# A change to a kernel

A Trainium2 kernel in raw Bass. Each change is traced through the code before it is run; then its result is given, and at the end why.

## The inputs

From the reference program:

~~~python
D_MODEL = 1024
BATCH = 1
SEQ = 512
DEPTH = 1
EPS = 1e-6
POOL_WINDOWS = (2, 4, 8, 16)
POOL_GROUPS = 4
POOL_WIDTH = D_MODEL // 2
POOL_GROUP_DIM = POOL_WIDTH // POOL_GROUPS
DN_HEADS = 8
DN_HEAD_DIM = 128
DN_WIDTH = DN_HEADS * DN_HEAD_DIM
CONV_WIDTH = 4
CHUNK = 64
PEER_HEADS = 8
N_KEYS = 128
N_EXPERTS = N_KEYS * N_KEYS
PEER_TOPK = 16
PEER_HALF = 128
PEER_QUERY_DIM = 2 * PEER_HALF
PEER_BLOCK = 64
SPLIT_POINTS = (
    POOL_WIDTH,
    POOL_WIDTH + 3 * DN_WIDTH,
    POOL_WIDTH + 4 * DN_WIDTH,
    POOL_WIDTH + 4 * DN_WIDTH + DN_HEADS,
    POOL_WIDTH + 4 * DN_WIDTH + 2 * DN_HEADS,
    POOL_WIDTH + 4 * DN_WIDTH + 2 * DN_HEADS + D_MODEL,
)
IN_COLS = POOL_WIDTH + 4 * DN_WIDTH + 2 * DN_HEADS + 2 * D_MODEL
SSD_HEADS = 16
SSD_HEAD_DIM = 64
SSD_INNER = SSD_HEADS * SSD_HEAD_DIM
SSD_GROUPS = 2
SSD_STATE = 128
SSD_CONV = 4
SSD_SCAN_CHUNK = CHUNK
CONV_DIM = SSD_INNER + 2 * SSD_GROUPS * SSD_STATE
SB_HEADS = 16
SB_HEAD_DIM = 64
SB_BLOCK = 128
def setup_inputs(seed=0):
    out = dict(first_inputs(seed))
    for name, value in second_inputs(seed + 1).items():
        if name != "x":
            out[name + "_2"] = value
    return out
def setup_inputs(seed=0):
    import zlib
    import numpy as np
    out = dict(_drawn_inputs(seed))
    spreads = {}
    factors = {'b_gate_2': 8.0, 'conv_b_2': 3.309}
    for name, (base, spread) in spreads.items():
        noise = np.random.default_rng([zlib.crc32(name.encode()), seed]).standard_normal(out[name].shape)
        drawn = base * np.exp(spread * noise) if base else spread * noise
        out[name] = __import__('jax').numpy.asarray(drawn.astype(out[name].dtype))
    for name, factor in factors.items():
        out[name] = (out[name] * factor).astype(out[name].dtype)
    return out
~~~

## The kernel

This version passes the check below. Parts that the changes do not touch are left out, as marked.

~~~python
from contextlib import ExitStack, contextmanager
import numpy as np
import concourse.bass as bass
from concourse import mybir
ALU = mybir.AluOpType
ACT = mybir.ActivationFunctionType
AX = mybir.AxisListType
F32 = mybir.dt.float32
F32R = mybir.dt.float32r
U32 = mybir.dt.uint32
P = 128
D = 1024
S = 512
DC = D // P
TT = S // P
EPS = 1e-6
RAW = 4
TILE = 1024
POOL_WINDOWS = (2, 4, 8, 16)
HEADS = 8
# ... lines 21 to 27 left out
N_MERGE = 32
N_OUT = 8
N_QUERY = 16
EARLY = 24
N_PEER = 2 * N_KEYS
N_PROJ2A = 20
N_SSD = 8
# ... lines 35 to 40 stand in the diff
def _col(name, n):
    COLS[name] = (sum(w for _, w in COLS.values()), n)
for _name, _n in (("mix_norm", 8), ("ffn_norm", 8), ("pre2", 8), ("pool_scale", 4), ("conv1", 24 * TAPS),
                  ("dn_norm", 1), ("conv2", 12 * TAPS), ("conv2_b", 12), ("ssd_norm", 8), ("gate2_b", 16),
                  ("d_skip", 8)):
# ... lines 46 to 49 left out
MISC, RAW_AT, SPLIT_AT, X_AT, R = 0, 6, 14, 22, 38
H_AT = R + 57
N_PAGES = R + 65
class Program:
    def __init__(self, nc, io):
        self.nc, self.io = nc, io
        self.base = 0
        self.total = io["stream"].shape[0]
        self.names = 0
        self.consts_end = 0
    def at(self, name, page, shape, dt=F32):
        self.names += 1
        assert page + int(np.prod(shape[1:])) * 4 / PAGE <= N_PAGES, (name, page, shape)
        return self.nc.alloc_sbuf_tensor_at(f"{name}_{self.names}", list(shape), dt,
                                            offset=SBUF_FROM + int(page * PAGE))
    def const(self, name, shape, dt=F32):
        at = self.consts_end
# ... lines 67 to 69 left out
    def banks(self, stack, n, name="bank"):
        self.names += 1
        return [stack.enter_context(self.nc.psum_tensor(f"{name}{b}_{self.names}", [P, 512], F32)) for b in range(n)]
    def sem(self, name):
        self.names += 1
        return self.nc.alloc_semaphore(f"{name}_{self.names}")
    def run(self, stage, *args, **kw):
        before = self.nc.snapshot_sems()
        result = stage(self, *args, **kw)
        self.nc.clear_and_free_semaphores(self.nc.allocated_since(before))
        self.nc.all_engine_barrier()
        return result
    def col(self, name, i=0):
        at = COLS[name][0] + i
# ... lines 84 to 88 left out
def place(t):
    k = t - PROJ2B_AT
    if 0 <= k < N_PROJ2B:
        return PROJ2B_AT + (k + DC) % N_PROJ2B
# ... lines 93 to 98 stand in the diff
        return t - N_CONV
    k = t - N_PROJ1
    if k < 2 * READY:
        return N_PROJ1 + 2 * k
# ... lines 103 to 110 stand in the diff
def stream_load(g, sp, n):
    base = g.base
    n = min(n, g.total - RAW - base)
    if n <= 0:
        return
    with steps(sp, 0, n, RAW) as i:
        for j in range(RAW):
            sp.wait_ge(g.high_split, i + (base + j + 1))
            sp.wait_ge(g.low_split, i + (base + j + 1))
            sp.dma_start(g.raw[:, j, :], g.io["stream"][i + (base + RAW + j)]).then_inc(g.raw_loaded[j], 16)
def split_high(g, act, i, j, slots=2):
    t = g.base + j
    act.wait_ge(g.raw_loaded[t % RAW], 4 * i + 16 * (t // RAW + 1))
    act.wait_ge(g.tile_used, i + (t + 3 - slots))
    act.activation(g.high[t % slots], g.raw[:, t % RAW, :], ACT.Copy).then_inc(g.high_split, 1)
def split_low(g, dve, i, j, slots=2):
    t = g.base + j
    dve.wait_ge(g.raw_loaded[t % RAW], 4 * i + 16 * (t // RAW + 1))
    dve.wait_ge(g.high_split, i + (t + 1))
    dve.tensor_tensor(g.low[t % slots], g.raw[:, t % RAW, :], g.high[t % slots], ALU.subtract).then_inc(g.low_split, 1)
def tile_done(g, eng, i, j):
    eng.wait_ge(g.tile_used, i + (g.base + j + 3))
def mm_columns(g, pe, t, out, chunks=DC, x=None, start=0, stop=None, slots=2):
    xh, xl = x or (g.xh, g.xl)
    hi, lo = g.high[t % slots], g.low[t % slots]
# ... lines 136 to 139 left out
        last = pe.matmul(out, lo[:, w], xh[:, c, :], start=False, stop=(c == chunks - 1))
# ... lines 141 to 150 left out
class TokenNorm:
    def __init__(self, g, page, stack, out_banks, rounds=1, small=None):
        self.g, self.rounds, self.small = g, rounds, small
        self.m = small[0].shape[2] if small else 0
        self.junk = [g.at("junk", page + 10 * r, [P, D]) for r in range(rounds)]
        self.rows = g.at("rows", page + 2, [P, 2, D])
        self.col = g.at("col", page + 6, [P, 2, TT, P])
        self.ss = g.at("ss", page + 8, [P, rounds, TT])
        self.rs = g.at("rs", page + 8.0625, [P, rounds, TT])
        self.var = g.at("var", page + 8.125, [P, rounds, TT])
        self.tmp = g.at("tmp", page + 8.1875, [P, rounds, TT])
        self.ws = g.at("ws", page + 9, [P, DC, 64]) if small else None
        self.turned_ps = g.banks(stack, out_banks, "turned") if isinstance(out_banks, int) else out_banks
        self.summed = [g.sem(f"summed{r}") for r in range(rounds)]
        self.rooted = [g.sem(f"rooted{r}") for r in range(rounds)]
        self.scaled, self.turned, self.columned, self.high, self.low, self.small_used, self.small_loaded = (
            g.sem(x) for x in ("scaled", "turned", "columned", "x_high", "x_low", "small_used", "small_loaded"))
# ... lines 168 to 178 left out
        done, n = self.rooted[r], 7 * t
# ... lines 180 to 188 left out
        done, n = self.rooted[r], 7 * t
# ... lines 190 to 195 left out
        done, n = self.rooted[r], 7 * t
        dve.wait_ge(done, n + 3)
        refine_root(dve, self.rs[:, r, one], self.var[:, r, one], self.tmp[:, r, one], done, n + 3)
    def scale_by_scalar(self, act, t):
# ... lines 200 to 203 left out
        act.activation(self.rows[:, t % 2, :], self.g.h[:, t, :], ACT.Copy,
                       scale=self.rs[:, r, t:t + 1]).then_inc(self.scaled, 1)
    def scale(self, dve, t):
        if t >= 2:
            dve.wait_ge(self.turned, 2 * t - 2)
        dve.tensor_scalar(self.rows[:, t % 2, :], self.g.h[:, t, :], self.rs[:, self.rounds - 1, t:t + 1], None,
                          ALU.mult).then_inc(self.scaled, 1)
    def turn(self, pe, t):
        pe.wait_ge(self.scaled, t + 1)
        banks = len(self.turned_ps)
        for half in range(2):
            k = 2 * t + half
            if k >= banks:
                pe.wait_ge(self.columned, k - banks + 1)
# ... lines 218 to 233 left out
    def split_columns(self, act, t):
        for half in range(2):
            k = 2 * t + half
            act.wait_ge(self.columned, k + 1)
            act.activation(self.g.xh[:, TT * half:TT * half + TT, t * P:t * P + P], self.col[:, k % 2, :, :],
                           ACT.Copy).then_inc(self.high, 1)
    def columns(self, dve, t, weight, lows=True):
        g = self.g
        for half in range(2):
            k = 2 * t + half
            dve.wait_ge(self.turned, k + 1)
            if k >= 2:
                dve.wait_ge(self.high, k - 1)
                dve.wait_ge(self.low, k - 1)
# ... lines 248 to 256 left out
    def lows(self, dve, t):
        g = self.g
        for half in range(2):
            k = 2 * t + half
            dve.wait_ge(self.high, k + 1)
            rows = slice(TT * half, TT * half + TT)
            dve.tensor_tensor(g.xl[:, rows, t * P:t * P + P], self.col[:, k % 2, :, :],
                              g.xh[:, rows, t * P:t * P + P], ALU.subtract).then_inc(self.low, 1)
def opening(g, weight, small):
    nc, io = g.nc, g.io
# ... lines 267 to 269 left out
    g.raw = g.at("raw", RAW_AT, [P, RAW, TILE])
    hl = g.at("split", SPLIT_AT, [P, 2, 2, TILE], F32R)
    g.high = [hl[:, s, 0, :] for s in range(2)]
    g.low = [hl[:, s, 1, :] for s in range(2)]
# ... lines 274 to 276 left out
    with ExitStack() as stack:
        norm = TokenNorm(g, R, stack, 4, small=small)
        with nc.Block() as block:
            @block.sync
            def _(sp):
                for t in range(TT):
                    sp.dma_start(g.h[:, t, :], io["x"][t * P:t * P + P, :]).then_inc(rows_loaded[t], 16)
                for j in range(RAW):
                    sp.dma_start(g.raw[:, j, :], io["stream"][place(j)]).then_inc(g.raw_loaded[j], 16)
            @block.scalar
            def _(act):
                act.dma_start(g.cols[:, :], io["cols"]).then_inc(cols_loaded, 16)
                act.dma_start(norm.ws[:, :, 0:norm.m], small[0]).then_inc(norm.small_loaded, 16)
                act.dma_start(g.heads[:, :], io["heads"]).then_inc(heads_loaded, 16)
# ... lines 291 to 357 left out
def constants(g):
# ... lines 359 to 369 left out
    g.raw_loaded = [g.sem(f"raw_loaded{j}") for j in range(RAW)]
    g.high_split = g.sem("high_split")
    g.low_split = g.sem("low_split")
# ... lines 373 to 378 left out
READY = 2
N_FRONT = N_CONV + N_FILL + 2 * READY
def delta_front(g, act_buf, rows_ps):
    nc, base = g.nc, g.base
# ... lines 383 to 413 left out
    g.ph = g.at("ph", R + 28, [P, len(POOL_WINDOWS), S], F32R)
    g.pl = g.at("pl", R + 32, [P, len(POOL_WINDOWS), S], F32R)
    g.yh = g.at("yh", R + 36, [P, HEADS, S], F32R)
    g.yl = g.at("yl", R + 44, [P, HEADS, S], F32R)
# ... lines 418 to 421 left out
    read, summed, done, cleared, silu, squared, rows_summed = (g.sem(x) for x in (
        "bank_read", "conv_step", "conv_out", "pad_cleared", "silu_done", "squared", "rows_summed"))
    soft, rows_cleared, turned, tail, last_spread, rate_made, root, rows_high, rows_low, mask_made = (
        g.sem(x) for x in ("softplus", "rows_cleared", "rows_turned", "scalars", "last_spread", "rate_made", "root",
                           "rows_high", "rows_low", "mask_made"))
# ... lines 427 to 443 left out
    with ExitStack() as stack:
# ... lines 445 to 458 left out
        with nc.Block() as block:
            @block.sync
            def _(sp):
                for p in range(N_FRONT):
                    n = base + p
                    sp.wait_ge(g.high_split, n + 1)
                    sp.wait_ge(g.low_split, n + 1)
                    sp.dma_start(g.raw[:, n % RAW, :], g.io["stream"][place(n + RAW)]).then_inc(g.raw_loaded[n % RAW], 16)
# ... lines 467 to 470 left out
            def _(pe):
# ... lines 472 to 632 left out
                for k in range(HEADS // 2):
                    h = 2 * k
                    tiles = fillers(k)
# ... lines 636 to 694 left out
            def _(act):
                def evict(f):
                    tile_done(g, act, 0, N_CONV + f)
                    bank = filler_bank(f)
# ... lines 699 to 701 left out
                    else:
                        func = ACT.Silu if f >= N_FILL - 2 else ACT.Copy
                        act.activation(act_buf[:, XA + f, :], bank[:, :], func).then_inc(evicted, 1)
# ... lines 705 to 729 left out
                for j in range(N_CONV):
                    split_high(g, act, 0, j + 2)
                    if j == 0:
# ... lines 733 to 738 left out
                        act.activation(t[0:8, :], t[0:8, :], ACT.Ln, bias=1.0).then_inc(soft, 1)
# ... lines 740 to 766 left out
                for k in range(HEADS // 2):
                    h = 2 * k
                    tiles = fillers(k)
# ... lines 770 to 812 left out
                for q in range(n_windows):
                    act.wait_ge(pool_scaled, q + 1)
                    act.activation(g.ph[:, q, :], pool_y[:, q, :], ACT.Copy).then_inc(p_high, 1)
                evict(N_FILL + 1)
                for h in range(HEADS):
                    act.wait_ge(y_made, h + 1)
                    act.activation(g.yh[:, h, :], y[:, h % 3, :], ACT.Copy).then_inc(y_high, 1)
# ... lines 820 to 822 left out
            def _(pool):
# ... lines 824 to 829 left out
                def window(q):
# ... lines 831 to 841 left out
                    pool.tensor_tensor(out, out, x, ALU.subtract).then_inc(pooled_all, 1)
# ... lines 843 to 898 left out
            def _(dve):
                def scaled(out, src, cols, h, sem):
# ... lines 901 to 904 left out
                for j in range(N_CONV):
# ... lines 906 to 931 left out
                    if j == 7:
# ... lines 933 to 935 left out
                        dve.tensor_tensor(left_c[:, :, :], last_ps[:, 0:32].rearrange("p (h c) -> p h c", c=TT),
                                          sum_c[:, :, :], ALU.subtract).then_inc(tail, 1)
# ... lines 938 to 942 left out
                    if j == 22:
                        dve.wait_ge(rows_high, 1)
                        dve.tensor_tensor(rows_l[:, :], rows[:, :], rows_h[:, :], ALU.subtract).then_inc(rows_low, 1)
# ... lines 946 to 961 left out
                for k in range(HEADS // 2):
                    h0 = 2 * k
                    tiles = fillers(k)
# ... lines 965 to 989 left out
                    for h in (h0, h0 + 1):
# ... lines 991 to 993 left out
                        dve.tensor_tensor(b["inv_t"][:, :, :], ident, b["part"][:, :, :],
                                          ALU.subtract).then_inc(m["inv_t_made"], 1)
                        dve.wait_ge(m["k_turned"], h + 1)
                        dve.wait_ge(m["first_t"], h + 1)
                        dve.tensor_tensor(b["inv"][:, :, :], ident, chunks(second[s]),
                                          ALU.subtract).then_inc(m["inv_first"], 1)
# ... lines 1000 to 1007 left out
                    for lv in range(1, LEVELS):
                        for h in (h0, h0 + 1):
# ... lines 1010 to 1012 left out
                            dve.tensor_tensor(per(b["inv_t"]), per(b["inv_t"]), first[s][:, :],
                                              ALU.subtract).then_inc(m["inv_t_made"], 1)
                        if lv == 1:
                            split_low(g, dve, 0, N_CONV + tiles[0] + 2)
                        if lv == 3:
                            split_low(g, dve, 0, N_CONV + tiles[1] + 2)
                        if lv == LEVELS - 1 and k < 3:
                            split_low(g, dve, 0, N_CONV + tiles[2] + 2)
# ... lines 1021 to 1042 left out
                split_low(g, dve, 0, N_CONV + N_FILL + 2)
                for q in range(n_windows):
                    dve.wait_ge(p_high, q + 1)
                    dve.tensor_tensor(g.pl[:, q, :], pool_y[:, q, :], g.ph[:, q, :], ALU.subtract).then_inc(p_low, 1)
                split_low(g, dve, 0, N_CONV + N_FILL + 3)
                for h in range(HEADS + 1):
# ... lines 1049 to 1054 left out
                                                 in1=wide[h % 4][:, :], op0=ALU.mult, op1=ALU.mult).then_inc(y_made, 1)
                    if h:
                        dve.wait_ge(y_high, h)
                        dve.tensor_tensor(g.yl[:, h - 1, :], y[:, (h - 1) % 3, :], g.yh[:, h - 1, :],
                                          ALU.subtract).then_inc(y_low, 1)
# ... lines 1060 to 1066 stand in the diff
    gate = g.at("gate", R + 52, [P, 2, S])
    m = g.at("merged", R + 54, [P, 3, S])
    gated, scaled, both, high, low = (g.sem(x) for x in ("gated", "scaled", "merged", "m_high", "m_low"))
    rows = g.sem("rows_loaded")
    GATE_A, IN_A, GATE_B, IN_B = range(4)
# ... lines 1072 to 1077 stand in the diff
        return sum(is_gate(kind) for _, kind in tiles[:p + 1])
    def ins_upto(p):
        return p + 1 - gates_upto(p)
    with ExitStack() as stack:
        banks = g.banks(stack, 4, "merge")
        with nc.Block() as block:
# ... lines 1084 to 1090 stand in the diff
                for p, (n, kind) in enumerate(tiles):
                    pe.wait_ge(g.low_split, base + p + 1)
                    if p >= 4:
                        if is_gate(tiles[p - 4][1]):
                            pe.wait_ge(gated, gates_upto(p - 4))
                        else:
                            pe.wait_ge(scaled, ins_upto(p - 4))
                    x, chunks = (None, DC) if is_gate(kind) else (a, a_chunks) if kind == IN_A else (b, DC)
                    mm_columns(g, pe, base + p, banks[p % 4][:, :], chunks, x).then_inc(g.tile_used, 1)
# ... lines 1100 to 1106 stand in the diff
                            act.wait_ge(scaled, 2 * n - 1 + kind // 2)
# ... lines 1108 to 1121 stand in the diff
                        by = g.ready[:, 2 * n + j, :]
                    else:
                        by = gate[:, j, :]
                        dve.wait_ge(gated, gates_upto(p))
                    tile_done(g, dve, 0, p)
                    dve.tensor_tensor(m[:, j, :], by, banks[p % 4][:, :], ALU.mult).then_inc(scaled, 1)
                    if kind == IN_B:
                        dve.wait_ge(scaled, 2 * n + 2)
                        dve.tensor_tensor(m[:, 2, :], m[:, 0, :], m[:, 1, :], ALU.add).then_inc(both, 1)
                        dve.wait_ge(high, n + 1)
                        dve.tensor_tensor(g.ml[:, n, :], m[:, 2, :], g.mh[:, n, :], ALU.subtract).then_inc(low, 1)
    g.base += len(tiles)
def mm_rows(pe, hi, lo, bank, xh, xl, half, start, stop):
    w = slice(half * 512, half * 512 + 512)
# ... lines 1136 to 1160 stand in the diff
            last.then_inc(g.tile_used, 1)
    last.then_inc(done, 1)
    if q == 2 * TT - 1:
        pe.wait_ge(done, 2 * TT)
# ... lines 1165 to 1180 stand in the diff
            def _(pe):
# ... lines 1182 to 1194 stand in the diff
                    norm.square(act, t)
                    norm.root_scalar(act, t)
                    if t:
                        norm.split_columns(act, t - 1)
                for c in range(2):
                    split_high(g, act, 0, N_OUT + c)
# ... lines 1201 to 1207 stand in the diff
                        dve.wait_ge(done, q + 1)
                        rows = g.h[:, t, q % 2 * 512:q % 2 * 512 + 512]
                        dve.tensor_tensor(rows, rows, out[q % 3][:, :], ALU.add).then_inc(added, 1)
                    norm.root_vector(dve, t)
                    norm.scale(dve, t)
                    if t:
                        norm.columns(dve, t - 1, weight)
                norm.columns(dve, TT - 1, weight)
                for c in range(2):
                    split_low(g, dve, 0, N_OUT + c)
# ... lines 1218 to 1224 stand in the diff
    ss = g.at("ss", R + 44, [P, TT, 2])
# ... lines 1226 to 1238 stand in the diff
                    sp.dma_start(g.io["out"][rows, w], res[:, q // 2, w]).then_inc(stored, 16)
                sp.wait_ge(stored, 16 * 2 * TT)
                for j in range(RAW):
                    sp.wait_ge(g.raw_loaded[j], 16 * (g.total // RAW))
# ... lines 1243 to 1252 stand in the diff
                        act.wait_ge(done, q + 1)
                        if q:
                            act.wait_ge(summed, q)
                        act.activation(junk[:, :], out[q][:, :], ACT.Square,
                                       accum_out=ss[:, t, q % 2:q % 2 + 1]).then_inc(summed, 1)
                    act.wait_ge(root, 8 * t + 3)
# ... lines 1259 to 1265 stand in the diff
                    var, inv, rs, tmp = (st[:, k, t:t + 1] for k in range(4))
                    n = 8 * t
                    dve.wait_ge(summed, 2 * t + 2)
                    dve.tensor_tensor(var, ss[:, t, 0:1], ss[:, t, 1:2], ALU.add).then_inc(root, 1)
# ... lines 1270 to 1276 left out
                    for q in (2 * t, 2 * t + 1):
                        w = slice(q % 2 * 512, q % 2 * 512 + 512)
                        dve.scalar_tensor_tensor(out=res[:, t, w], in0=out[q][:, :], scalar=rs, in1=wp[:, w],
                                                 op0=ALU.mult, op1=ALU.mult).then_inc(scaled, 1)
                    for q in (2 * t, 2 * t + 1):
                        w = slice(q % 2 * 512, q % 2 * 512 + 512)
                        dve.wait_ge(scaled, q + 1)
                        dve.tensor_tensor(res[:, t, w], res[:, t, w], g.h[:, t, w], ALU.add).then_inc(added, 1)
    g.base += N_OUT
# ... lines 1286 to 1288 left out
def top16(dve, n, values, work, best, at, picked, passed, count, meanwhile=None):
# ... lines 1290 to 1307 left out
GROUP = 32
# ... lines 1309 to 1317 left out
    done, chunk = {}, FIRST_DOWN * DC
# ... lines 1319 to 1328 left out
def peer_route(g):
    nc, base = g.nc, g.base
# ... lines 1331 to 1338 left out
    g.gate = g.at("gate", R, [P, S // GROUP, 4, GROUP])
# ... lines 1340 to 1343 left out
    gate = g.at("gate", R + 37, [P, S])
# ... lines 1345 to 1348 left out
    total = g.at("total", R + 39.75, [P, 2, HEADS])
# ... lines 1350 to 1370 left out
     chosen_made, turned, kept, activated, second_made, first_made, pool_made, act_made, apart, negated, product, read, h_saved) = (
        g.sem(x) for x in (
            "passed", "pool_passed", "act_passed", "query_read", "scored", "score_read", "key_picked", "key_kept",
            "counted", "summed", "picked", "pick_step", "exp_done", "chosen", "turned", "kept", "activated", "second_hot",
            "first_hot", "first_hot_by_pool", "first_hot_by_act", "apart", "negated",
            "product", "read", "h_saved"))
# ... lines 1377 to 1381 left out
    with ExitStack() as stack:
        qb = g.banks(stack, 4, "query")
        sb = g.banks(stack, 4, "score")
        down, bank = qb[0:3], qb[3]
        with nc.Block() as block:
# ... lines 1387 to 1393 left out
            def _(pe):
# ... lines 1395 to 1402 left out
                for j in range(N_QUERY):
                    pe.wait_ge(g.low_split, base + j + 1)
# ... lines 1405 to 1410 left out
                def down_chunk():
# ... lines 1412 to 1414 left out
                    if c == 0:
                        pe.wait_ge(g.low_split, base + N_QUERY + j + 1)
                        pe.wait_ge(activated, j + 1)
                    last = mm_columns(g, pe, base + N_QUERY + j, down[j % 3][:, :], start=c, stop=c + 1,
                                      slots=2 if j < n_spread else 4)
                    if c == DC - 1:
                        last.then_inc(g.tile_used, 1)
                def turn(t):
# ... lines 1423 to 1430 left out
                    pe.transpose(bank[:, 2 * P:3 * P], res[:, :], g.ident[:, :]).then_inc(turned, 1)
# ... lines 1432 to 1455 left out
            def _(act):
# ... lines 1457 to 1474 left out
                def negate(t):
                    act.activation(less[:, :], gate[:, t * P:t * P + P], ACT.Copy, scale=-1.0).then_inc(negated, 1)
                def distance(n):
                    t = n * QUAD + QUAD - 1
                    act.activation(hot1[:, n % 4, QUAD - 1, :], count[:, :], ACT.Abs, scale=-1.0,
                                   bias=first[:, t:t + 1]).then_inc(apart, 1)
                def last_row(n):
# ... lines 1482 to 1485 left out
                    act.activation(hot, hot, ACT.Relu, scale=less[:, t % P:t % P + 1],
                                   bias=gate[:, t:t + 1]).then_inc(act_made, 1)
# ... lines 1488 to 1548 left out
            def _(pool):
# ... lines 1550 to 1556 left out
                def low(j):
                    split_low(g, pool, 0, N_QUERY + j + 2)
                def rows(n):
# ... lines 1560 to 1563 left out
                    pool.tensor_scalar(hot1[:, n % 4, BY_VECTOR, :], count[:, :], first[:, at:at + 1],
                                       gate[:, at:at + 1], ALU.is_equal, ALU.mult).then_inc(pool_made, 1)
# ... lines 1566 to 1583 left out
            def _(dve):
# ... lines 1585 to 1612 left out
                def keep(t):
                    dve.wait_ge(turned, t + 1)
                    for r, out in enumerate((first, second, gate)):
                        dve.tensor_copy(out[:, t * P:t * P + P], bank[:, r * P:r * P + P]).then_inc(kept, 1)
# ... lines 1617 to 1700 left out
                def low(k):
# ... lines 1702 to 1716 left out
    before = n - n_banks if n >= n_banks else max(m for m in range(n_up) if m % n_banks == n) - n_up
# ... lines 1718 to 1722 left out
        last = mm_rows(pe, g.high[e], g.low[e], out, wh[:, e, rows], wl[:, e, rows], q % 2, k == 0, k == 1)
# ... lines 1724 to 1735 left out
def peer_early(g):
    nc, base = g.nc, g.base
    SL, B, UP = 4, 4, 6
    gate, w, wh, wl = g.gate, g.early_w, g.early_wh, g.early_wl
# ... lines 1740 to 1742 left out
    with ExitStack() as stack:
        up = g.banks(stack, UP, "up")
        with nc.Block() as block:
# ... lines 1746 to 1777 left out
            def _(act):
                def high(b, j):
# ... lines 1780 to 1835 left out
    pe.matmul(bank, wh, uh, start=start, stop=False, skip_group_check=True)
    pe.matmul(bank, wh, ul, start=False, stop=False, skip_group_check=True)
    return pe.matmul(bank, wl, uh, start=False, stop=stop, skip_group_check=True)
def peer_experts(g, dt_ps, norm_weight, small, first_weight, rows_to):
    nc, base = g.nc, g.base
    B = 4
# ... lines 1842 to 1845 left out
    gate = g.at("gate", R, [P, S // GROUP, B, GROUP])
# ... lines 1847 to 1866 left out
    joined, up_high, up_low, last_high, last_low, last_done, last_added, wn_loaded, weighted, stored = (g.sem(x) for x in (
# ... lines 1868 to 1872 left out
    def raw(k):
# ... lines 1874 to 1887 left out
    with ExitStack() as stack:
# ... lines 1889 to 1892 left out
        with nc.Block() as block:
# ... lines 1894 to 1932 left out
            def _(pe):
                def down_tile(q, j):
                    pe.wait_ge(d_low, 4 * q + (j + 1))
                    pe.wait_ge(activated, 4 * q + (j + 1))
                    hi, lo, bank = g.high[j % 2], g.low[j % 2], down[j % 2][:, :]
# ... lines 1938 to 2294 left out
def project_ssd(g, act_buf, rows_ps):
    nc, base = g.nc, g.base
# ... lines 2297 to 2310 left out
    read, summed, done, cleared, silu = (g.sem(x) for x in (
        "bank_read", "conv_step", "conv_out", "pad_cleared", "silu_done"))
    soft, turned, tail, spread, rate = (g.sem(x) for x in ("softplus", "turned", "scalars", "last_spread", "rate"))
    with ExitStack() as stack:
# ... lines 2315 to 2317 left out
        with nc.Block() as block:
# ... lines 2319 to 2339 left out
            def _(act):
                def finish(j):
                    n = j - n_plain
                    act.wait_ge(done, n + 1)
                    act.activation(act_buf[:, j, :], mixed[:, j % 2, :], ACT.Silu,
                                   bias=g.col("conv2_b", n)).then_inc(silu, 1)
# ... lines 2346 to 2425 left out
    nc, base = g.nc, g.base
# ... lines 2427 to 2621 left out
def project_attention(g, ssd_buf, act_buf):
    nc, base = g.nc, g.base
    g.yh = g.at("yh", R + 36, [P, DC, S], F32R)
    g.yl = g.at("yl", R + 44, [P, DC, S], F32R)
# ... lines 2626 to 2630 left out
    read, squared, summed, root, scaled, high, low = (g.sem(x) for x in (
# ... lines 2632 to 2634 left out
    with ExitStack() as stack:
        out = g.banks(stack, 4, "proj")
        means = g.banks(stack, SSD_GROUPS, "mean")
        with nc.Block() as block:
# ... lines 2639 to 2642 left out
            def _(pe):
                for j in range(N_PROJ2B):
                    pe.wait_ge(g.low_split, base + j + 1)
# ... lines 2646 to 2653 left out
            def _(act):
# ... lines 2655 to 2660 left out
                for j in range(N_PROJ2B):
# ... lines 2662 to 2672 left out
                    else:
                        act.wait_ge(scaled, j - 2 * DC + 1)
# ... lines 2675 to 2677 left out
                    if 0 <= n < DC:
                        act.wait_ge(scaled, n + 1)
                        act.activation(g.yh[:, n, :], y[:, n % 2, :], ACT.Copy).then_inc(high, 1)
            @block.vector
            def _(dve):
                for j in range(N_PROJ2B):
# ... lines 2684 to 2696 left out
                    if 0 <= n < DC:
                        dve.wait_ge(high, n + 1)
                        dve.tensor_tensor(g.yl[:, n, :], y[:, n % 2, :], g.yh[:, n, :], ALU.subtract).then_inc(low, 1)
                    n = j - SCALE
                    if 0 <= n < DC:
                        if n >= 2:
                            dve.wait_ge(low, n - 1)
                        dve.scalar_tensor_tensor(out=y[:, n % 2, :], in0=ssd_buf[:, SZ + n, :],
                                                 scalar=g.col("ssd_norm", n), in1=r[:, n // per, :], op0=ALU.mult,
                                                 op1=ALU.mult).then_inc(scaled, 1)
    g.base += N_PROJ2B
def stick_breaking(g, act_buf):
# ... lines 2709 to 2711 left out
    g.oh = g.at("oh", R + AQ, [P, DC, S], F32R)
    g.ol = g.at("ol", R + AK, [P, DC, S], F32R)
# ... lines 2714 to 2726 left out
    with ExitStack() as stack:
# ... lines 2728 to 2733 left out
        with nc.Block() as block:
            @block.tensor
            def _(pe):
# ... lines 2737 to 2746 left out
                def sums(u):
                    s = u % 2
                    for half, ready in ((soft_hi, soft_high), (soft_lo[s], soft_low)):
                        pe.wait_ge(ready, u + 1)
# ... lines 2751 to 2787 left out
            def _(act):
                def softplus(u):
# ... lines 2790 to 2796 left out
                    act.activation(tmp[:, :], tmp[:, :], ACT.Ln, bias=1.0).then_inc(log_made, 1)
# ... lines 2798 to 2833 left out
            def _(dve):
# ... lines 2835 to 2843 left out
                def gate(n):
# ... lines 2845 to 2848 left out
                    dve.tensor_copy(g.oh[:, n, :], z).then_inc(o_high, 1)
                    dve.wait_ge(o_high, n + 1)
                    dve.tensor_tensor(g.ol[:, n, :], z, g.oh[:, n, :], ALU.subtract)
                def split_soft(u):
# ... lines 2853 to 2857 left out
                    dve.tensor_tensor(soft_lo[u % 2][:, :], soft[u % 2][:, :], soft_hi[:, :],
                                      ALU.subtract).then_inc(soft_low, 1)
# ... lines 2860 to 2865 left out
                for u in range(SB_HEADS):
                    if u + 1 < SB_HEADS:
                        split_soft(u + 1)
                    if u % 2 == 0 and u:
                        gate(u // 2 - 1)
# ... lines 2871 to 2873 left out
                gate(pairs - 1)
def build(nc, io):
    g = Program(nc, io)
    constants(g)
    with ExitStack() as stack:
        act1 = g.at("act1", R, [P, N_PROJ1, S])
        rows1 = g.banks(stack, 1, "rows1")[0]
# ... lines 2881 to 2887 stand in the diff
    rows2 = nc.dram_tensor("rows2", [S, D], F32, kind="Internal").ap()
    with ExitStack() as stack:
        dt_ps = g.banks(stack, 1, "dt")[0]
        g.run(peer_experts, dt_ps, "pre2", io["w_dt"], io["final_norm"], rows2)
        act2 = g.at("act2a", R, [P, N_PROJ2A, S])
        g.run(project_ssd, act2, dt_ps)
    act2b = g.at("act2b", R, [P, AZ + DC, S])
# ... lines 2895 to 2901 stand in the diff
def _tiles(w):
    k, n = w.shape
    t = w.reshape(k // P, P, n // P, P).transpose(2, 1, 0, 3).reshape(n // P, P, k)
    return np.pad(t, ((0, 0), (0, 0), (0, TILE - k)))
def _columns(v):
    return np.asarray(v).reshape(-1, P).T
def layout(a):
# ... lines 2909 to 2913 left out
    stream.append(np.stack([ga, _tiles(a["w_pool_up"][0]), gb, _tiles(a["w_dn_up"][0])], 1).reshape(-1, P, TILE))
# ... lines 2915 to 2919 left out
    stream.append(np.stack([down[EARLY:].reshape(-1, 4, P, TILE), up[EARLY:].reshape(-1, 4, P, TILE)], 1)
                  .reshape(-1, P, TILE))
# ... lines 2922 to 2925 left out
    stream.append(np.stack([_tiles(w2[:, g0:g0 + D]), _tiles(a["w_ssd_proj_2"][0]), _tiles(w2[:, g0 + D:]),
                            _tiles(a["w_sb_proj_2"][0])], 1).reshape(-1, P, TILE))
    stream.append(a["w_out_2"][0].reshape(DC, P, D))
    stream = np.concatenate(stream)
    assert len(stream) == N_TILES
# ... lines 2931 to 2950 left out
def program(nc, shapes):
    io = {k: nc.dram_tensor(f"in_{k}", s, F32, kind="ExternalInput").ap() for k, s in shapes.items()}
    io["out"] = nc.dram_tensor("out", [S, D], F32, kind="ExternalOutput").ap()
    return build(nc, io)
# ... lines 2955 to 2962 left out
~~~

## The check

Each version is built for the chip and then run in the instruction-level simulator with its race detector on. The run must end, and the outputs must be finite and agree with the reference within bounds. A version can fail by a data race, a semaphore race, a deadlock, NaN or inf, wrong values, a read of memory that it has not written, or a refusal by the build. The simulator fills memory that was never written with NaN and refuses most reads of bytes that still belong to an earlier tile.

## Change 1, to the kernel above

~~~diff
--- before.py
+++ after.py
@@ -35,6 +35,7 @@
 N_PROJ2B = 24
 N_TILES = N_PROJ1 + N_MERGE + N_OUT + N_QUERY + N_PEER + N_PROJ2A + N_SSD + N_PROJ2B + N_MERGE + N_OUT
 PROJ2B_AT = N_PROJ1 + N_MERGE + N_OUT + N_QUERY + N_PEER + N_PROJ2A + N_SSD
+MERGE2_AT = N_TILES - N_OUT - N_MERGE
 EXPERTS_AT = N_PROJ1 + N_MERGE + N_OUT + N_QUERY + 2 * EARLY
 EXPERT_ORDER = (1, 4, 5, 2, 3, 6, 7, 8)
 COLS = {}
@@ -93,6 +94,8 @@
     if EXPERTS_AT < t < EXPERTS_AT + 2 * (N_KEYS - EARLY):
         n, k = divmod(t - EXPERTS_AT - 1, 8)
         return EXPERTS_AT + 8 * n + EXPERT_ORDER[k]
+    if t - MERGE2_AT in (N_MERGE - 3, N_MERGE - 2):
+        return 2 * MERGE2_AT + 2 * N_MERGE - 5 - t
     if t < N_CONV:
         return Q + t
     if t < N_PROJ1:
@@ -103,8 +106,8 @@
     if k < 4 * READY:
         return N_PROJ1 + 2 * (k - 2 * READY) + 1
     return t
-def stream_load_each(g, sp, n):
-    for t in range(g.base, min(g.base + n, g.total - RAW)):
+def stream_load_each(g, sp, n, start=0):
+    for t in range(g.base + start, min(g.base + n, g.total - RAW)):
         sp.wait_ge(g.high_split, t + 1)
         sp.wait_ge(g.low_split, t + 1)
         sp.dma_start(g.raw[:, t % RAW, :], g.io["stream"][place(t + RAW)]).then_inc(g.raw_loaded[t % RAW], 16)
@@ -1060,7 +1063,24 @@
                 split_low(g, dve, 0, N_CONV + N_FILL + 4)
                 split_low(g, dve, 0, N_CONV + N_FILL + 5)
     g.base += N_FRONT
-def merge(g, a, a_chunks, b, rows_from, ready, page, bias=None):
+class OutSlots:
+    AHEAD = 5
+    def __init__(self, g, n_tiles, pages):
+        extra = [g.at(f"out_tile{c}", page, [P, 2, TILE], F32R) for c, page in enumerate(pages)]
+        self.base = g.base + n_tiles
+        k = self.base % 2
+        self.high = [e[:, 0, :] for e in extra[:4]] + [g.high[k], g.high[1 - k]] + [e[:, 0, :] for e in extra[4:]]
+        self.low = [e[:, 1, :] for e in extra[:4]] + [g.low[k], g.low[1 - k]] + [e[:, 1, :] for e in extra[4:]]
+def out_split_high(g, act, slots, c):
+    t = slots.base + c
+    act.wait_ge(g.raw_loaded[t % RAW], 16 * (t // RAW + 1))
+    act.activation(slots.high[c], g.raw[:, t % RAW, :], ACT.Copy).then_inc(g.high_split, 1)
+def out_split_low(g, dve, slots, c):
+    t = slots.base + c
+    dve.wait_ge(g.raw_loaded[t % RAW], 16 * (t // RAW + 1))
+    dve.wait_ge(g.high_split, t + 1)
+    dve.tensor_tensor(slots.low[c], g.raw[:, t % RAW, :], slots.high[c], ALU.subtract).then_inc(g.low_split, 1)
+def merge(g, a, a_chunks, b, rows_from, ready, page, out_pages, bias=None):
     nc, base = g.nc, g.base
     g.mh = g.at("mh", page, [P, DC, S], F32R)
     g.ml = g.at("ml", page + 8, [P, DC, S], F32R)
@@ -1072,6 +1092,11 @@
     tiles = []
     for n in range(DC):
         tiles += [(n, GATE_A), (n, IN_A), (n, GATE_B), (n, IN_B)] if n >= ready else [(n, IN_A), (n, IN_B)]
+    if not ready:
+        tiles[-3:] = [(n, GATE_B), (n, IN_A), (n, IN_B)]
+    last = len(tiles) - 1
+    g.merged, g.last_gate = m, gate
+    g.slots = slots = OutSlots(g, len(tiles), out_pages)
     def is_gate(kind):
         return kind in (GATE_A, GATE_B)
     def gates_upto(p):
@@ -1084,7 +1109,7 @@
             @block.sync
             def _(sp):
                 sp.dma_start(g.h[:, :, :], rows_from.rearrange("(t p) d -> p t d", p=P)).then_inc(rows, 16)
-                stream_load_each(g, sp, len(tiles))
+                stream_load_each(g, sp, len(tiles) + RAW)
                 sp.wait_ge(rows, 16)
             @block.tensor
             def _(pe):
@@ -1100,7 +1125,15 @@
             @block.scalar
             def _(act):
                 for p, (n, kind) in enumerate(tiles):
-                    split_high(g, act, 0, p + 2)
+                    if p < last - 1:
+                        split_high(g, act, 0, p + 2)
+                    elif p == last - 1:
+                        tile_done(g, act, 0, last - 2)
+                        for c in range(4):
+                            out_split_high(g, act, slots, c)
+                    else:
+                        tile_done(g, act, 0, last - 1)
+                        out_split_high(g, act, slots, 4)
                     if is_gate(kind):
                         tile_done(g, act, 0, p)
                         if n > ready:
@@ -1108,14 +1141,18 @@
                         b_col = g.col(bias, n + DC * (kind // 2)) if bias else 0.0
                         act.activation(gate[:, kind // 2, :], banks[p % 4][:, :], ACT.Sigmoid,
                                        bias=b_col).then_inc(gated, 1)
-                    if kind == IN_B:
+                    if kind == IN_B and p < last:
                         act.wait_ge(both, n + 1)
                         act.activation(g.mh[:, n, :], m[:, 2, :], ACT.Copy).then_inc(high, 1)
             @block.vector
             def _(dve):
                 for p, (n, kind) in enumerate(tiles):
-                    split_low(g, dve, 0, p + 2)
-                    if is_gate(kind):
+                    if p < last - 1:
+                        split_low(g, dve, 0, p + 2)
+                    else:
+                        for c in range(4) if p == last - 1 else (4,):
+                            out_split_low(g, dve, slots, c)
+                    if is_gate(kind) or p == last:
                         continue
                     j = kind // 2
                     if n < ready:
@@ -1136,25 +1173,23 @@
     pe.matmul(bank, xh, hi[:, w], start=start, stop=False, skip_group_check=True)
     pe.matmul(bank, xh, lo[:, w], start=False, stop=False, skip_group_check=True)
     return pe.matmul(bank, xl, hi[:, w], start=False, stop=stop, skip_group_check=True)
-class OutSlots:
-    def __init__(self, g, pages):
-        extra = [g.at(f"out_tile{c + 2}", page, [P, 2, TILE], F32R) for c, page in enumerate(pages)]
-        self.high = g.high + [e[:, 0, :] for e in extra]
-        self.low = g.low + [e[:, 1, :] for e in extra]
-def out_split_high(g, act, slots, c):
-    t = g.base + c
-    act.wait_ge(g.raw_loaded[t % RAW], 16 * (t // RAW + 1))
-    act.activation(slots.high[c], g.raw[:, t % RAW, :], ACT.Copy).then_inc(g.high_split, 1)
-def out_split_low(g, dve, slots, c):
-    t = g.base + c
-    dve.wait_ge(g.raw_loaded[t % RAW], 16 * (t // RAW + 1))
-    dve.wait_ge(g.high_split, t + 1)
-    dve.tensor_tensor(slots.low[c], g.raw[:, t % RAW, :], slots.high[c], ALU.subtract).then_inc(g.low_split, 1)
-def out_bank(g, pe, slots, q, bank, done):
+def last_merged_vector(g, dve, bank, scaled, both):
+    dve.tensor_tensor(g.merged[:, 1, :], g.last_gate[:, 1, :], bank[:, :], ALU.mult).then_inc(scaled, 1)
+    dve.wait_ge(scaled, 1)
+    dve.tensor_tensor(g.merged[:, 2, :], g.merged[:, 0, :], g.merged[:, 1, :], ALU.add).then_inc(both, 1)
+def last_merged_high(g, act, both, high):
+    act.wait_ge(both, 1)
+    act.activation(g.mh[:, DC - 1, :], g.merged[:, 2, :], ACT.Copy).then_inc(high, 1)
+def last_merged_low(g, dve, high, low):
+    dve.wait_ge(high, 1)
+    dve.tensor_tensor(g.ml[:, DC - 1, :], g.merged[:, 2, :], g.mh[:, DC - 1, :], ALU.subtract).then_inc(low, 1)
+def out_bank(g, pe, slots, q, bank, done, last_low):
     w = slice(q // 2 * P, q // 2 * P + P)
     for c in range(N_OUT):
         if q == 0:
             pe.wait_ge(g.low_split, g.base + c + 1)
+            if c == N_OUT - 1:
+                pe.wait_ge(last_low, 1)
         last = mm_rows(pe, slots.high[c], slots.low[c], bank[:, :], g.mh[:, c, w], g.ml[:, c, w], q % 2, c == 0,
                        c == N_OUT - 1)
         if q == 2 * TT - 1 and c < N_OUT - 1:
@@ -1165,16 +1200,18 @@
         pe.sem_inc(g.tile_used, 1)
 def mix_out_norm(g, weight, keys_page):
     nc, base = g.nc, g.base
-    slots = OutSlots(g, (R + 20, R + 24, R + 28, R + 32, R + 36, R + 40))
+    slots = g.slots
     g.keys = g.at("keys", keys_page, [P, 2 * HEADS, N_KEYS])
     done, added, keys_loaded = g.sem("out_done"), g.sem("rows_added"), g.sem("keys_loaded")
+    last_scaled, last_both, last_high, last_low = (g.sem(x) for x in ("last_scaled", "last_both", "last_high", "last_low"))
     with ExitStack() as stack:
         out = g.banks(stack, 3, "out")
+        last_bank = g.banks(stack, 1, "last_merge")[0]
         norm = TokenNorm(g, R + 44, stack, 4)
         with nc.Block() as block:
             @block.sync
             def _(sp):
-                stream_load_each(g, sp, N_OUT)
+                stream_load_each(g, sp, N_OUT, RAW)
                 sp.dma_start(g.keys[:, :, :], g.io["keys"]).then_inc(keys_loaded, 16)
                 sp.wait_ge(keys_loaded, 16)
             @block.tensor
@@ -1182,13 +1219,15 @@
                 for q in range(2 * TT):
                     if q >= 3:
                         pe.wait_ge(added, q - 2)
-                    out_bank(g, pe, slots, q, out[q % 3], done)
+                    out_bank(g, pe, slots, q, out[q % 3], done, last_low)
                     if q % 2 and q >= 3:
                         norm.turn(pe, q // 2 - 1)
                 norm.turn(pe, TT - 1)
             @block.scalar
             def _(act):
-                for c in range(2, N_OUT):
+                out_split_high(g, act, slots, OutSlots.AHEAD)
+                last_merged_high(g, act, last_both, last_high)
+                for c in range(OutSlots.AHEAD + 1, N_OUT):
                     out_split_high(g, act, slots, c)
                 for t in range(TT):
                     act.wait_ge(added, 2 * t + 2)
@@ -1201,7 +1240,10 @@
                 norm.split_columns(act, TT - 1)
             @block.vector
             def _(dve):
-                for c in range(2, N_OUT):
+                last_merged_vector(g, dve, last_bank, last_scaled, last_both)
+                out_split_low(g, dve, slots, OutSlots.AHEAD)
+                last_merged_low(g, dve, last_high, last_low)
+                for c in range(OutSlots.AHEAD + 1, N_OUT):
                     out_split_low(g, dve, slots, c)
                 for t in range(TT):
                     for q in (2 * t, 2 * t + 1):
@@ -1218,7 +1260,7 @@
     g.base += N_OUT
 def mix_out_finish(g):
     nc, base = g.nc, g.base
-    slots = OutSlots(g, tuple(X_AT + 4 * c for c in range(4)) + (R, R + 4))
+    slots = g.slots
     wp = g.at("norm_post", R + 8, [P, D])
     junk = g.at("junk", R + 10, [P, 512])
     res = g.at("res", R + 36, [P, TT, D])
@@ -1226,13 +1268,15 @@
     st = g.at("stats", R + 44.5, [P, 4, TT])
     done, loaded, summed, root, scaled, added, stored = (g.sem(x) for x in (
         "out_done", "post_loaded", "summed", "root", "scaled", "added", "stored"))
+    last_scaled, last_both, last_high, last_low = (g.sem(x) for x in ("last_scaled", "last_both", "last_high", "last_low"))
     with ExitStack() as stack:
         out = g.banks(stack, 2 * TT, "out")
+        last_bank = out[3]
         with nc.Block() as block:
             @block.sync
             def _(sp):
                 sp.dma_start(wp[:, :], g.io["norm_post"]).then_inc(loaded, 16)
-                stream_load_each(g, sp, N_OUT)
+                stream_load_each(g, sp, N_OUT, RAW)
                 for q in range(2 * TT):
                     rows, w = slice(q // 2 * P, q // 2 * P + P), slice(q % 2 * 512, q % 2 * 512 + 512)
                     sp.wait_ge(added, q + 1)
@@ -1243,10 +1287,12 @@
             @block.tensor
             def _(pe):
                 for q in range(2 * TT):
-                    out_bank(g, pe, slots, q, out[q], done)
+                    out_bank(g, pe, slots, q, out[q], done, last_low)
             @block.scalar
             def _(act):
-                for c in range(2, N_OUT):
+                out_split_high(g, act, slots, OutSlots.AHEAD)
+                last_merged_high(g, act, last_both, last_high)
+                for c in range(OutSlots.AHEAD + 1, N_OUT):
                     out_split_high(g, act, slots, c)
                 for t in range(TT):
                     for q in (2 * t, 2 * t + 1):
@@ -1259,7 +1305,10 @@
                     act.activation(st[:, 2, t:t + 1], st[:, 1, t:t + 1], ACT.Sqrt).then_inc(root, 1)
             @block.vector
             def _(dve):
-                for c in range(2, N_OUT):
+                last_merged_vector(g, dve, last_bank, last_scaled, last_both)
+                out_split_low(g, dve, slots, OutSlots.AHEAD)
+                last_merged_low(g, dve, last_high, last_low)
+                for c in range(OutSlots.AHEAD + 1, N_OUT):
                     out_split_low(g, dve, slots, c)
                 dve.wait_ge(loaded, 16)
                 for t in range(TT):
@@ -2881,7 +2930,8 @@
         g.run(opening, "mix_norm", (io["w_ba"], rows1[0:64, :]))
         g.run(delta_front, act1, rows1)
     g.ready = act1
-    g.run(merge, (g.ph, g.pl), len(POOL_WINDOWS), (g.yh, g.yl), io["x"], READY, R + 4)
+    g.run(merge, (g.ph, g.pl), len(POOL_WINDOWS), (g.yh, g.yl), io["x"], READY, R + 4,
+          tuple(R + 20 + 4 * c for c in range(6)))
     g.run(mix_out_norm, "ffn_norm", R)
     g.run(peer_route)
     g.run(peer_early)
@@ -2895,7 +2945,8 @@
     g.run(ssd, act2, act2b)
     g.run(project_attention, act2, act2b)
     g.run(stick_breaking, act2b)
-    g.run(merge, (g.yh, g.yl), DC, (g.oh, g.ol), rows2, 0, R + 20, "gate2_b")
+    g.run(merge, (g.yh, g.yl), DC, (g.oh, g.ol), rows2, 0, R + 20,
+          tuple(X_AT + 4 * c for c in range(4)) + (R, R + 4), "gate2_b")
     g.run(mix_out_finish)
     assert g.base == g.total
     return g
~~~

### Trace

**Step 1. Hunks in order.**
- `MERGE2_AT` is new. `place` swaps stream tiles 29 and 30 of the second merge.
- `stream_load_each` gains `start`.
- `OutSlots`, `out_split_high` and `out_split_low` move ahead of `merge`. There are six extra [P,2,1024] tiles, and `g.high[k]`, `g.high[1-k]` become slots 4 and 5.
- `merge` gains `out_pages`, reorders its last tiles when `ready` is 0, and keeps `g.merged`, `g.last_gate` and `g.slots`.
- Merge sync loads RAW more tiles.
- Merge ACT and DVE split output tiles 0..4 at the last two positions and skip the last IN_B's product, sum and split.
- `last_merged_*` are new. `out_bank` waits on `last_low` at c=7.
- `mix_out_norm` and `mix_out_finish` take the shared slots, a `last_bank`, four new semaphores, and split only c=5..7.
- `build` passes the pages.

**Step 2. `place`.** MERGE2_AT equals PROJ2B_AT + 24, so the earlier PROJ2B branch (k<24) does not catch these tiles. For t=M+29 the result is 2M+64-5-M-29 = M+30, and for M+30 it is M+29. Layout stacks ga, ssd_proj, gb, sb_proj, so for n=7 tiles 28..31 are GATE_A, IN_A, GATE_B, IN_B. After the swap the order is GATE_B, IN_A, IN_B. `tiles[-3:] = [(n, GATE_B), (n, IN_A), (n, IN_B)]` agrees, with n=7 left by the loop. Both tiles are loaded by `stream_load_each` at t=M+25 and M+26, which calls `place`. Data and operand order match.

**Step 3. Page size and first-merge space.** `h` is 16 KiB and fills R+57..R+65, so a page is 2 KiB. First merge:
- `ready` R..R+4, mh R+4..12, ml R+12..20.
- ph R+28..32, pl R+32..36, yh R+36..44, yl R+44..52.
- gate R+52..54, merged R+54..57.

An out tile is 8 KiB, or 4 pages: R+20, 24, 28, 32, 36, 40. Tiles 2 and 3 lie on ph and pl. Do any readers of ph or pl remain? There are 2·2+6·4=28 tiles, so last=27. Positions 24..27 are GATE_A, IN_A, GATE_B, IN_B, and the last reader of ph/pl is p=25=last-2. ACT runs `tile_done(g, act, 0, last - 2)` before slots 0..3, so those matmuls have completed. The low halves follow `dve.wait_ge(g.high_split, t + 1)`. Tiles on yh (slots 6, 7) are written only in the next stage.

**Step 4. Second-merge space.** mh is R+20..28 and ml R+28..36, with a at R+36..52. Out tiles are X_AT+0, 4, 8, 12 and R, R+4. The X pages hold xh and xl, which gates read. The last gate is now p=29=last-2, exactly the tile waited for. The values of AQ and AK are left out. Pages R..R+8 are written only after the stage barrier, as slots 6 and 7, so oh or ol there would already be dead.

**Step 5. Slots 4 and 5.** k=base_new%2. Tile last-1 is base_new-2, in slot k; tile last is in slot 1-k. Slot 4=`g.high[k]` is written after `tile_done(g, act, 0, last - 1)`. Slot 5 is written in the next stage, after the last matmul. At the end of `mix_out_norm`, `split_high(N_OUT+0)` writes slot k under tile_used >= base+9, meaning output tile 6 has been used in q=7. That is later on PE than tile 4, and matmuls complete in order. N_OUT+1 waits for base+10, past tile 5. Both reuses are covered.

**Step 6. Raw loads and progress in merge.** Sync now runs t=base..base_new+3 and loads up to base_new+7.
- First merge, p=25: ACT and DVE split tile base+27, so sync can load base_new+3.
- p=26: ACT splits c=0..3, then handles GATE_B. DVE's lows wait on each high, then sync loads base_new+4 after low_split reaches base_new+1.
- p=27: ACT splits c=4 once tile 26 is done; DVE follows.
- - PE p=27 needs low_split base+28, from DVE p=25.

Second merge: the bound total-RAW is base_new+4, so the range ends at the same t. Later `start=RAW` gives base+4..base+7 in the first output stage and an empty range in the last. No tile is loaded twice or missed, and the final count 16*(total//RAW) is reached. There is no cycle.

**Step 7. Merge semaphores after reordering.** GATE_B at p=29 has `wait_ge(scaled, 2*7-1+1)` = 14, which is n=6's two products; gate row 1 is then free. IN_A at p=30 waits gated 16, set by ACT at p=29, before ACT's splits. PE p=31 reuses bank 3 after p=27 (6, IN_B), scaled 14. PE p=30 reuses bank 2 after gate p=26. ACT handles mh for n<7 only, so `both` and `high` reach 7 without a waiter for 8. All are reachable.

**Step 8. The deferred product.** `last_merged_vector` reads `bank` without a tile_used wait, and nobody in merge waits for the last matmul. Is that ordered? `run` ends each stage with `self.nc.all_engine_barrier()`, and the Block also closes. The passing `stick_breaking` writes g.ol with no increment and the next stage's PE reads it. That shows stage ends order a DVE completion, though not by itself a PE one. The bodies of Block and barrier are not shown. The Trainium skill warns that a nop's increment would not signal matmul completion, while a drain would. Slots' semaphores are also cleared and freed at this point, which would need quiet engines. No printed line shows a missing drain, so this is the principal residual risk.

**Step 9. Which bank.** The last tile uses banks[27%4]=banks[31%4]=3. Both merges run after the `rows1` and `dt` stacks are closed. `mix_out_norm` allocates three `out`, then `last_merge`: the fourth from the same state; with `TokenNorm`'s four that makes 8. `mix_out_finish` takes out[3] of 8. With allocation in sequence, both name the same physical bank. Freeing a bank emits no printed write. In finish, q=3 overwrites bank 3, but PE passed `pe.wait_ge(last_low, 1)` in q=0, and last_low follows high, both, scaled and the bank's read. There is no collision either, since q=0 writes bank 0.

**Step 10. Do gate and merged survive?** `TokenNorm` at R+44: junk 44..46, rows 46..50, col 50..52, ss/rs/var/tmp from 52 to about 52.2, ws absent since small is None. The read is `g.last_gate[:, 1, :]` at R+53..54, untouched; merged is R+54..57, untouched. Only gate row 0 is overlapped, and it is dead. In finish: wp R+8..10, junk R+10, res R+36..44, ss R+44, st R+44.5. All are clear. Keys take R..R+4, where `ready` is dead.

**Step 11. Output-stage progress.** ACT: high 5, then waits `last_both`, then 6 and 7. DVE: product, `wait_ge(scaled, 1)`, sum, low 5, `wait_ge(high, 1)`, low for chunk 7, then 6 and 7. PE reads mh/ml chunk 7 only at c=7, after last_low. Since slots.base equals the advanced g.base, the low_split numbers agree. The DVE product has one PSUM input, which is legal.

**Step 12. Weighing.** No fault is found on any schedule traced. The riskiest new access is the DVE read of bank 3 after the merge stage, closed by `self.nc.all_engine_barrier()` and the matching fourth allocation. The overwrite of ph/pl and x is closed by `tile_done(g, act, 0, last - 2)`. The version is expected to pass; if the barrier did not cover the matmul, a data race on bank 3 would come first.

Verdict before the run: it passes the check (chance of passing: 87 in 100).

### Result

The version read memory that it had not written, or went out of bounds.

~~~text
RuntimeError: Attempt to read data for psum tensor last_merge0_211 (id: 20) accessed memory that's potentially conflicting with
  - merge3_201 (line 73, 
~~~

## Why change 1 failed

Another version passed the same check. Against the failing version:

~~~diff
--- before.py
+++ after.py
@@ -1104,7 +1104,7 @@
     def ins_upto(p):
         return p + 1 - gates_upto(p)
     with ExitStack() as stack:
-        banks = g.banks(stack, 4, "merge")
+        banks = g.banks(stack, 3, "merge") + [g.last_bank]
         with nc.Block() as block:
             @block.sync
             def _(sp):
@@ -1206,7 +1206,7 @@
     last_scaled, last_both, last_high, last_low = (g.sem(x) for x in ("last_scaled", "last_both", "last_high", "last_low"))
     with ExitStack() as stack:
         out = g.banks(stack, 3, "out")
-        last_bank = g.banks(stack, 1, "last_merge")[0]
+        last_bank = g.last_bank
         norm = TokenNorm(g, R + 44, stack, 4)
         with nc.Block() as block:
             @block.sync
@@ -1270,8 +1270,9 @@
         "out_done", "post_loaded", "summed", "root", "scaled", "added", "stored"))
     last_scaled, last_both, last_high, last_low = (g.sem(x) for x in ("last_scaled", "last_both", "last_high", "last_low"))
     with ExitStack() as stack:
-        out = g.banks(stack, 2 * TT, "out")
-        last_bank = out[3]
+        last_bank = g.last_bank
+        out = g.banks(stack, 2 * TT - 1, "out")
+        out.insert(3, last_bank)
         with nc.Block() as block:
             @block.sync
             def _(sp):
@@ -2930,9 +2931,11 @@
         g.run(opening, "mix_norm", (io["w_ba"], rows1[0:64, :]))
         g.run(delta_front, act1, rows1)
     g.ready = act1
-    g.run(merge, (g.ph, g.pl), len(POOL_WINDOWS), (g.yh, g.yl), io["x"], READY, R + 4,
-          tuple(R + 20 + 4 * c for c in range(6)))
-    g.run(mix_out_norm, "ffn_norm", R)
+    with ExitStack() as stack:
+        g.last_bank = g.banks(stack, 1, "last_merge")[0]
+        g.run(merge, (g.ph, g.pl), len(POOL_WINDOWS), (g.yh, g.yl), io["x"], READY, R + 4,
+              tuple(R + 20 + 4 * c for c in range(6)))
+        g.run(mix_out_norm, "ffn_norm", R)
     g.run(peer_route)
     g.run(peer_early)
     rows2 = nc.dram_tensor("rows2", [S, D], F32, kind="Internal").ap()
@@ -2945,9 +2948,11 @@
     g.run(ssd, act2, act2b)
     g.run(project_attention, act2, act2b)
     g.run(stick_breaking, act2b)
-    g.run(merge, (g.yh, g.yl), DC, (g.oh, g.ol), rows2, 0, R + 20,
-          tuple(X_AT + 4 * c for c in range(4)) + (R, R + 4), "gate2_b")
-    g.run(mix_out_finish)
+    with ExitStack() as stack:
+        g.last_bank = g.banks(stack, 1, "last_merge")[0]
+        g.run(merge, (g.yh, g.yl), DC, (g.oh, g.ol), rows2, 0, R + 20,
+              tuple(X_AT + 4 * c for c in range(4)) + (R, R + 4), "gate2_b")
+        g.run(mix_out_finish)
     assert g.base == g.total
     return g
 def _tiles(w):
~~~

The decisive rule is the check's own, and the message applies it: the simulator refuses most reads of bytes that still belong to an earlier tile.

In `merge`, `banks = g.banks(stack, 4, "merge")` owns the four banks. The last IN_B matmul, p=27 in the first merge, writes `banks[27 % 4]`, that is `merge3`. The change makes DVE skip it (`or p == last`). That stack then closes, and `mix_out_norm` makes a new tensor, `last_bank = g.banks(stack, 1, "last_merge")[0]`. `g.banks` numbers every name, so it is a different tensor. Nothing writes it before `last_merged_vector` multiplies `bank[:, :]`. The message names exactly this pair: a read of `last_merge0_211` against `merge3_201`.

`mix_out_finish` has the same pattern with `last_bank = out[3]`; that stage was not reached.

The repair allocates one `g.last_bank` in a stack around both stages and uses that handle as merge's fourth bank, as `last_bank`, and through `out.insert(3, last_bank)`. This cures the ownership fault and no longer depends on allocation order.

The PSUM page says nothing resets data within a process, and the message shows that the two tensors overlap, so in the first merge a chip would likely read the right product. Only the checker objects there. The second pair's overlap was not run.

The trace in hindsight. Step 9 went wrong. It found the overlap, `banks[27%4]`=3 and "the fourth from the same state", then took the matching address as permission: "both name the same physical bank. Freeing a bank emits no printed write." It never tested that against the stated check, which refuses most reads of bytes still held by an earlier tile.

The printed code showed it beforehand. `banks` enters a fresh `nc.psum_tensor` with a new numbered name, the `with ExitStack()` of `merge` ends before the read, and no instruction in `mix_out_norm` writes `last_merge`. By contrast `g.merged` and `g.last_gate` cross the stage as the same handles.

Step 8 put the residual risk on the barrier, and step 12 repeated this and cited the matching fourth allocation as what closes the access; that allocation is the fault. Step 8 also speaks of the slots' semaphores being cleared. `run` clears only semaphores allocated inside the stage, while `g.raw_loaded`, `g.high_split` and `g.low_split` come from `constants`. The remaining counts hold on recount.

To carry over. When a change moves the read of a PSUM result past the stage that produced it, check that the reader uses the producer's own tensor handle, still allocated. Most reads through a new tensor that lands on the same bank, made before anything has written it, are refused by this simulator even though the bytes are the right ones.
